# A change to a kernel

A Trainium2 kernel in Tile. Each change is traced through the code before it is run; then its result is given, and at the end why.

## The inputs

From the reference program:

~~~python
D_MODEL = 1024
BATCH = 1
SEQ = 1024
DEPTH = 1
CHUNK = 64
N_META = 16
HEAD_DIM = 64
Q_BLOCK = 128
POOL_WINDOWS = (2, 4, 8, 16)
N_POOL_GROUPS = 4
POOL_WIDTH = D_MODEL // 4
POOL_GROUP = POOL_WIDTH // N_POOL_GROUPS
FOX_HEADS = (3 * D_MODEL // 8) // HEAD_DIM
FOX_WIDTH = FOX_HEADS * HEAD_DIM
SB_HEADS = (3 * D_MODEL // 8) // HEAD_DIM
SB_WIDTH = SB_HEADS * HEAD_DIM
MIX_WIDTH = POOL_WIDTH + FOX_WIDTH + SB_WIDTH
IN_WIDTH = POOL_WIDTH + 3 * FOX_WIDTH + FOX_HEADS + 3 * SB_WIDTH
IN_SPLITS = (
    POOL_WIDTH,
    POOL_WIDTH + FOX_WIDTH,
    POOL_WIDTH + 2 * FOX_WIDTH,
    POOL_WIDTH + 3 * FOX_WIDTH,
    POOL_WIDTH + 3 * FOX_WIDTH + FOX_HEADS,
    POOL_WIDTH + 3 * FOX_WIDTH + FOX_HEADS + SB_WIDTH,
    POOL_WIDTH + 3 * FOX_WIDTH + FOX_HEADS + 2 * SB_WIDTH,
)
D_FF = ((8 * D_MODEL // 3 + 255) // 256) * 256
EPS = 1e-6
kernel_name = 'hymba_pool_fox_stickbreak_trunk'
_drawn_inputs = setup_inputs
def setup_inputs(seed: int = 0) -> dict:
    key = jax.random.key(seed)
    ks = jax.random.split(key, 15)
    f32 = jnp.float32
    n = jax.random.normal
    return {
        'x': n(ks[0], (BATCH, SEQ, D_MODEL), f32),
        'meta_tokens': n(ks[1], (N_META, D_MODEL), f32),
        'norm1': 1.0 + 0.05 * n(ks[2], (DEPTH, D_MODEL), f32),
        'w_in': n(ks[3], (DEPTH, D_MODEL, IN_WIDTH), f32) * D_MODEL ** -0.5,
        'forget_bias': jax.random.uniform(ks[4], (DEPTH, FOX_HEADS), f32, 1.0, 4.0),
        'pool_w': n(ks[5], (DEPTH, N_POOL_GROUPS, POOL_GROUP, POOL_GROUP), f32) * POOL_GROUP ** -0.5,
        'pool_scale': 1.0 + 0.1 * n(ks[6], (DEPTH, POOL_WIDTH), f32),
        'fox_out_gain': 1.0 + 0.05 * n(ks[7], (DEPTH, FOX_WIDTH), f32),
        'sb_out_gain': 1.0 + 0.05 * n(ks[8], (DEPTH, SB_WIDTH), f32),
        'w_out': n(ks[9], (DEPTH, MIX_WIDTH, D_MODEL), f32) * MIX_WIDTH ** -0.5,
        'norm2': 1.0 + 0.05 * n(ks[10], (DEPTH, D_MODEL), f32),
        'w_gate': n(ks[11], (DEPTH, D_MODEL, D_FF), f32) * D_MODEL ** -0.5,
        'w_up': n(ks[12], (DEPTH, D_MODEL, D_FF), f32) * D_MODEL ** -0.5,
        'w_down': n(ks[13], (DEPTH, D_FF, D_MODEL), f32) * D_FF ** -0.5,
        'final_norm': 1.0 + 0.05 * n(ks[14], (D_MODEL,), f32),
    }
def setup_inputs(seed=0):
    import zlib
    import numpy as np
    out = dict(_drawn_inputs(seed))
    spreads = {}
    factors = {}
    for name, (base, spread) in spreads.items():
        noise = np.random.default_rng([zlib.crc32(name.encode()), seed]).standard_normal(out[name].shape)
        drawn = base * np.exp(spread * noise) if base else spread * noise
        out[name] = __import__('jax').numpy.asarray(drawn.astype(out[name].dtype))
    for name, factor in factors.items():
        out[name] = (out[name] * factor).astype(out[name].dtype)
    return out
~~~

## The kernel

This version passes the check below.

~~~python
from contextlib import ExitStack
import concourse.bass as bass
import concourse.tile as tile
from concourse import mybir
from concourse.masks import make_identity
from concourse._compat import with_exitstack
F32 = mybir.dt.float32
F32R = mybir.dt.float32r
BF16 = mybir.dt.bfloat16
AF = mybir.ActivationFunctionType
ALU = mybir.AluOpType
PSUM = bass.MemoryType.PSUM
D = 1024
KD = 8
NM = 16
SEQ = 1024
L = NM + SEQ
NH = 6
FF = 22
EPS = 1e-6
NB = 9
T0 = 528
KPIECES = ((0, 264), (264, 264), (528, 512))
NEG = -1e30
@with_exitstack
def hymba_trunk(
    ctx: ExitStack,
    tc: tile.TileContext,
    xT: bass.AP,
    xtok: bass.AP,
    w_in: bass.AP,
    w_fl: bass.AP,
    fbias: bass.AP,
    pool_w: bass.AP,
    pool_scale: bass.AP,
    gains: bass.AP,
    w_out: bass.AP,
    norm1: bass.AP,
    norm2: bass.AP,
    w_gate: bass.AP,
    w_up: bass.AP,
    w_down: bass.AP,
    final_norm: bass.AP,
    out: bass.AP,
):
    nc = tc.nc
    V, S, G, PE = nc.vector, nc.scalar, nc.gpsimd, nc.tensor
    def pool(name, side=None, space=None, bufs=1):
        kw = {}
        if side is not None:
            kw["side"] = side
        if space is not None:
            kw["space"] = space
        return tc.tile_pool(name=name, bufs=bufs, reuse_waits="tile", **kw)
    uid = [0]
    def T(p, shape, dt, tag, bufs=1):
        uid[0] += 1
        return p.tile(list(shape), dt, tag=tag, bufs=bufs, name=f"{tag}_{uid[0]}")
    PAIRS = [((i >= 3), (2 + i - 3 if i >= 3 else 11 + i), 2 * (i % 3), (2 + i - 3 if i >= 3 else 5 + i))
             for i in (0, 3, 4, 5, 1, 2)]
    def zero_r(eng, ap):
        eng.memset(ap.bitcast(F32), 0.0)
    def hi_pool(o, i):
        G.tensor_scalar(o, i, 1.0, 0.0, ALU.mult, ALU.add)
    ps = ctx.enter_context(pool("ps", space=PSUM))
    cst = ctx.enter_context(pool("cst"))
    attn_stack = ExitStack()
    at = attn_stack.enter_context(pool("at"))
    hp_stack = ExitStack()
    hp = hp_stack.enter_context(pool("hp", side="right"))
    x0_stack = ExitStack()
    x0 = x0_stack.enter_context(pool("x0", side="right"))
    r1_stack = ExitStack()
    r1 = r1_stack.enter_context(pool("r1", side="right"))
    def mm(tag, shape, bufs):
        return T(ps, shape, F32, tag, bufs)
    MMB, SB_, OB = 2, 4, 2
    WB = 5
    S.preload_act_table_set("natural_log_exp_and_others")
    st_stack = ExitStack()
    sp_ = st_stack.enter_context(pool("st"))
    for tag, n in (("pt", 3), ("nt", 2), ("op", 2)):
        for _ in range(n):
            T(at, [128, 512], F32, tag, n)
    ident = cst.tile([128, 128], F32, name="ident")
    make_identity(nc, ident)
    identb = cst.tile([128, 128], BF16, name="identb")
    V.tensor_copy(identb, ident)
    n1 = cst.tile([128, KD], F32, name="n1")
    nc.scalar.dma_start(n1, norm1)
    n2 = cst.tile([128, KD], F32, name="n2")
    nc.scalar.dma_start(n2, norm2)
    gn = cst.tile([128, 6], F32, name="gn")
    nc.scalar.dma_start(gn, gains)
    psc = cst.tile([128, 2], F32, name="psc")
    nc.scalar.dma_start(psc, pool_scale)
    fb = cst.tile([6, 1], F32, name="fb")
    nc.scalar.dma_start(fb, fbias)
    epst = cst.tile([128, 1], F32, name="epst")
    V.memset(epst, EPS)
    mhalf = cst.tile([128, NB], F32, name="mhalf")
    V.memset(mhalf, -0.5)
    sel = cst.tile([128, NH], F32R, name="sel")
    tv = T(sp_, [128, NH], F32, "c0")
    G.memset(tv, 0.0)
    for sh in (0, 32):
        G.affine_select(tv, tv, pattern=[[-1, NH]], compare_op=ALU.not_equal,
                        fill=1.0, base=-sh, channel_multiplier=1)
    V.tensor_copy(sel, tv)
    cmask = []
    for strict in range(2):
        m = cst.tile([128, 128], BF16, name=f"cmask{strict}")
        tmp3 = T(sp_, [128, 128], F32, "c3")
        G.memset(tmp3, 0.0)
        G.affine_select(tmp3, tmp3, pattern=[[-1, 128]], compare_op=ALU.is_gt if strict else ALU.is_ge,
                        fill=NEG, base=0, channel_multiplier=1)
        V.tensor_copy(m, tmp3)
        cmask.append(m)
    hmean = cst.tile([128, 128], F32R, name="hmean")
    zero_r(V, hmean)
    tmp4 = T(sp_, [128, 128], F32, "c3")
    V.memset(tmp4, 1.0 / 64.0)
    V.tensor_copy(hmean[0:64, 0:64], tmp4[0:64, 0:64])
    V.tensor_copy(hmean[64:128, 64:128], tmp4[64:128, 64:128])
    ones = T(sp_, [128, 128], F32R, "ones")
    tmp5 = T(sp_, [128, 128], F32, "c3")
    V.memset(tmp5, 1.0)
    V.tensor_copy(ones, tmp5)
    def wpart(c, hf):
        raw = T(r1, [128, 2, 128], F32, "wr", 4)
        nc.sync.dma_start(raw, w_in[c, :, 2 * hf:2 * hf + 2, :])
        wh = T(r1, [128, 2, 128], F32R, "wh", WB)
        hi_pool(wh, raw)
        wl = T(r1, [128, 2, 128], F32R, "wl", WB)
        WPE[0].tensor_tensor(wl, raw, wh, ALU.subtract)
        return wh, wl
    WPE = [V]
    def wflat(parts):
        return [(parts[k // 2][0][:, k % 2, :], parts[k // 2][1][:, k % 2, :]) for k in range(KD)]
    def wload(c):
        return wflat([wpart(c, hf) for hf in range(4)])
    xs = {}
    def xhi(k, t0, n):
        if t0 < T0:
            return xs["h0", k // 2][:, k % 2, t0:t0 + n]
        return xs["h1", k // 2][:, k % 2, t0 - T0:t0 - T0 + n]
    def xlo(k, t0, n):
        if t0 < T0:
            return xs["l0", k][:, t0:t0 + n]
        return xs["l1", k // 2][:, k % 2, t0 - T0:t0 - T0 + n]
    first_q = [mm("o", [128, 512], OB) for _ in range(2)]
    first_k = [mm("s", [128, 512], SB_) for _ in range(3)]
    sums = [mm("s", [128, 512], SB_)] + [mm("mm", [128, 512], MMB) for _ in range(2)]
    C0 = PAIRS[0][1]
    acc = T(sp_, [128, L], F32, "acc")
    raws = {}
    def square(k):
        if k == 0:
            S.activation(acc, raws[k], AF.Square)
            return
        sq = T(sp_, [128, L], F32, "sq", 2)
        S.activation(sq, raws[k], AF.Square)
        (G if k in (1, 3, 5) else V).tensor_tensor(acc, acc, sq, ALU.add)
    for k in range(KD):
        raws[k] = T(sp_, [128, L], F32, "xr", 4)
        nc.sync.dma_start(raws[k], xT[:, k, :])
        if k % 2 == 0:
            wq = wpart(C0, k // 2)
            wk = wpart(C0 + 3, k // 2)
        if k % 2 == 0:
            xs["h0", k // 2] = T(x0, [128, 2, T0], F32R, "xa", 4)
            xs["h1", k // 2] = T(hp, [128, 2, 512], F32R, "x1", 8)
            xs["l1", k // 2] = T(hp, [128, 2, 512], F32R, "x1", 8)
        xs["l0", k] = T(x0, [128, T0], F32R, "xb", 8)
        for t0, n in ((0, T0), (T0, 512)):
            rw = raws[k][:, t0:t0 + n]
            S.activation(xhi(k, t0, n), rw, AF.Copy, scale=n1[:, k:k + 1])
            V.scalar_tensor_tensor(xlo(k, t0, n), rw, n1[:, k:k + 1], xhi(k, t0, n), ALU.mult, ALU.subtract)
        if k >= 2:
            square(k - 2)
        for ww, xx in ((0, xhi), (0, xlo), (1, xhi)):
            st, sp2 = k == 0 and (ww, xx) == (0, xhi), k == KD - 1 and ww == 1
            for j in range(2):
                PE.matmul(first_q[j], wq[ww][:, k % 2, :], xx(k, NM + 512 * j, 512),
                          start=st, stop=sp2)
            for i, (t0, n) in enumerate(KPIECES):
                PE.matmul(first_k[i][:, :n], wk[ww][:, k % 2, :], xx(k, t0, n), start=st, stop=sp2)
    square(KD - 2)
    square(KD - 1)
    sqh = T(sp_, [128, L], F32R, "sqh")
    S.copy(sqh, acc)
    sql = T(sp_, [128, L], F32R, "sq", 2)
    V.tensor_tensor(sql, acc, sqh, ALU.subtract)
    for i, (t0, n) in enumerate(KPIECES):
        PE.matmul(sums[i][:, :n], ones, sqh[:, t0:t0 + n], start=True, stop=False)
        PE.matmul(sums[i][:, :n], ones, sql[:, t0:t0 + n], start=False, stop=True)
    rbc = T(r1, [128, L], F32, "rbc")
    for i, (t0, n) in enumerate(KPIECES):
        S.activation(rbc[:, t0:t0 + n], sums[i][:, :n], AF.Ln, scale=1.0 / D, bias=epst[:, 0:1])
    for t0, n in KPIECES:
        S.activation(rbc[:, t0:t0 + n], rbc[:, t0:t0 + n], AF.Exp, scale=-0.5)
    csum = T(r1, [128, L], F32R, "csum")
    wfl = T(r1, [128, 112], F32R, "wfl")
    def forget_weights():
        flr = T(sp_, [128, KD, 6], F32, "flr")
        nc.sync.dma_start(flr, w_fl)
        zero_r(G, wfl)
        fv = flr.rearrange("p a b -> p (a b)")
        V.tensor_copy(wfl[:, 0:48], fv)
        V.tensor_tensor(wfl[:, 64:112], fv, wfl[:, 0:48], ALU.subtract)
        zero_r(G, csum)
    def forget_gates():
        fl = T(r1, [128, L], F32, "cb", 1)[0:6, :]
        e = T(ap_, [128, L], F32, "P", 4)[0:6, :]
        for t0, n in KPIECES:
            pf = mm("mm", [128, 512], MMB)
            i = 0
            for k in range(KD):
                for xx in (xhi, xlo):
                    PE.matmul(pf[0:70, :n], wfl[:, 6 * k:6 * k + 70], xx(k, t0, n), start=i == 0, stop=i == 15)
                    i += 1
            S.copy(fl[:, t0:t0 + n], pf[64:70, :n])
            V.tensor_tensor(fl[:, t0:t0 + n], pf[0:6, :n], fl[:, t0:t0 + n], ALU.add)
            yield 2.3
        G.tensor_tensor(fl, fl, rbc[0:6, :], ALU.mult)
        G.tensor_scalar(fl, fl, fb[:, 0:1], -1.0, ALU.add, ALU.mult)
        S.activation(e, fl, AF.Abs)
        S.activation(e, e, AF.Exp, scale=-1.0)
        S.activation(e, e, AF.Ln, bias=1.0)
        G.tensor_scalar(fl, fl, 0.0, None, ALU.max)
        G.tensor_tensor(e, fl, e, ALU.add)
        V.tensor_tensor_scan(fl, e, e, 0.0, ALU.add, ALU.max)
        hi_pool(csum[0:6, :], fl)
        G.tensor_tensor(csum[32:38, :], fl, csum[0:6, :], ALU.subtract)
    def proj_piece(w, t0, n, out_):
        p = mm("mm", [128, 512], MMB)
        out_.append(p)
        i = 0
        for k in range(KD):
            for ww, xx in ((0, xhi), (0, xlo), (1, xhi)):
                PE.matmul(p[:, :n], w[k][ww], xx(k, t0, n), start=i == 0, stop=i == 23)
                i += 1
            if k in (2, 5):
                yield 1.94 * n / 512
        yield 1.3 * n / 512
    class Pair:
        pass
    def new_queries(pr):
        pr.q1 = [[T(at, [128, 512], F32R, "q1", 6) for _ in range(2)][::-1] for _ in range(2)]
        pr.q2 = [[T(at, [128, 512], F32R, "q2", 6) for _ in range(2)][::-1] for _ in range(2)]
    def queries(pr, j, p):
        t = T(at, [128, 512], F32, "pt", 3)
        V.scalar_tensor_tensor(t, p, 0.125, rbc[:, NM + 512 * j:NM + 512 * j + 512], ALU.mult, ALU.mult)
        first = pr is prs[0]
        for h in range(2):
            a, b = 64 * h, 64 * (1 - h)
            hi, lo = pr.q1[h][j], pr.q2[h][j]
            zero_r(G, lo[b:b + 64, :])
            hi_pool(hi[a:a + 64, :], t[a:a + 64, :])
            S.copy(hi[b:b + 64, :], t[a:a + 64, :])
            (V if first or h else G).tensor_tensor(lo[a:a + 64, :], t[a:a + 64, :], hi[a:a + 64, :], ALU.subtract)
    def keys(pr, t0, n, p):
        t = T(at, [128, 512], F32, "pt", 3)
        V.tensor_tensor(t[:, :n], p[:, :n], rbc[:, t0:t0 + n], ALU.mult)
        for h in range(2):
            a, b = 64 * h, 64 * (1 - h)
            src = t[a:a + 64, :n]
            dh = pr.k1[h][a:a + 64, t0:t0 + n]
            dl = pr.k1[h][b:b + 64, t0:t0 + n]
            first = pr is prs[0]
            hi_pool(dh, src)
            (V if first else G).tensor_tensor(dl, src, dh, ALU.subtract)
    def values(pr, cv):
        w = wload(cv)
        pr.v = [T(at, [128, NB, 128], F32R, "v", 4) for _ in range(2)]
        for h in range(2):
            zero_r(G, pr.v[h][:, 0, :])
        todo = None
        def turn(t, b0, nb):
            tp = mm("mm", [128, 4, 128], MMB)
            c = 0
            for i in range(nb):
                m = NM if b0 + i == 0 else 128
                PE.transpose(tp[:m, i, :], t[:, c:c + m], ident)
                c += m
            for i0, rows, ni in (((0, NM, 1), (1, 128, 2)) if b0 == 0 else ((0, 128, nb),)):
                for h in range(2):
                    src = tp[:rows, i0:i0 + ni, 64 * h:64 * h + 64]
                    dh = pr.v[h][:rows, b0 + i0:b0 + i0 + ni, 64 * h:64 * h + 64]
                    dl = pr.v[h][:rows, b0 + i0:b0 + i0 + ni, 64 - 64 * h:128 - 64 * h]
                    S.copy(dh, src)
                    V.tensor_tensor(dl, src, dh, ALU.subtract)
        for t0, n, b0, nb in ((0, NM + 256, 0, 3), (NM + 256, 256, 3, 2), (T0, 512, 5, 4)):
            o = []
            yield from proj_piece(w, t0, n, o)
            t = T(at, [128, 512], F32, "pt", 3)
            V.tensor_tensor(t[:, :n], o[0][:, :n], rbc[:, t0:t0 + n], ALU.mult)
            if todo is not None:
                turn(*todo)
                yield 0.5
            todo = (t, b0, nb)
        turn(*todo)
        yield 0.5
    def new_keys(pr):
        pr.k1 = [T(at, [128, L], F32R, "k1", 4) for _ in range(2)]
    def project(pr, c):
        WPE[0] = G
        w = wload(c + 3)
        new_keys(pr)
        for t0, n in KPIECES:
            o = []
            yield from proj_piece(w, t0, n, o)
            keys(pr, t0, n, o[0])
        w = wload(c)
        new_queries(pr)
        for j in (1, 0):
            o = []
            yield from proj_piece(w, NM + 512 * j, 512, o)
            queries(pr, j, o[0])
        yield from values(pr, c + 6)
    def project_first(pr, c):
        forget_weights()
        new_queries(pr)
        for j in (1, 0):
            queries(pr, j, first_q[j])
        new_keys(pr)
        for i, (t0, n) in enumerate(KPIECES):
            keys(pr, t0, n, first_k[i])
        for _ in values(pr, c + 6):
            pass
    def head_out(po, h, op):
        n = op.shape[1]
        a, b = 64 * h, 64 * (1 - h)
        t = T(at, [128, 512], F32, "nt", 2)
        S.copy(t[a:a + 64, :n], po[b:b + 64, :])
        V.tensor_tensor(op[a:a + 64, :], po[a:a + 64, :], t[a:a + 64, :n], ALU.add)
    def head_norm(op, gi, yt, last=False):
        hi = S.copy if last else hi_pool
        sq = T(at, [128, 512], F32, "nt", 2)
        S.activation(sq, op, AF.Square)
        sh = T(ap_, [128, 512], F32R, "ph", 3) if last else T(at, [128, 512], F32R, "pt", 3)
        hi(sh, sq)
        sl = T(at, [128, 512], F32R, "nt", 2)
        V.tensor_tensor(sl, sq, sh, ALU.subtract)
        pm = mm("o", [128, 512], OB)
        PE.matmul(pm, hmean, sh, start=True, stop=False)
        PE.matmul(pm, hmean, sl, start=False, stop=True)
        f = T(at, [128, 512], F32, "nt", 2)
        S.activation(f, pm, AF.Ln, bias=epst[:, 0:1])
        S.activation(f, f, AF.Exp, scale=-0.5)
        V.scalar_tensor_tensor(yt, op, gn[:, gi:gi + 1], f, ALU.mult, ALU.mult)
    def pieces(i):
        nk = NM + 128 * (i + 1)
        npc = -(-nk // 512)
        wd = -(-nk // npc)
        wd += wd % 2
        return nk, [(k0, min(nk, k0 + wd)) for k0 in range(0, nk, wd)]
    def scores(pr, h, t, ii, k0, k1, nk, strict):
        n = k1 - k0
        qc = slice(256 * (t % 2) + 128 * ii, 256 * (t % 2) + 128 * ii + 128)
        s = mm("s", [128, 512], SB_)
        PE.matmul(s[:, :n], pr.q1[h][t // 2][:, qc], pr.k1[h][:, k0:k1], start=True, stop=False,
                  skip_group_check=True)
        PE.matmul(s[:, :n], pr.q2[h][t // 2][:, qc], pr.k1[h][:, k0:k1], start=False,
                  stop=k1 < nk, skip_group_check=True)
        if k1 == nk:
            PE.matmul(s[:, n - 128:n], identb, cmask[strict], start=False, stop=True, skip_group_check=True)
        return s[:, :n]
    FGS = 4
    DEEP = (1, 1, 1, 1, 2, 2, 3, 3)
    SBM, SBR = 6, {0: (0, 1, 3, 4), 4: (), 5: (0, 2, 4)}
    sb_count = [0]
    def sb_scores(pr, h, t, _):
        pr.pt = []
        for ii in range(2):
            nk, pcs = pieces(2 * t + ii)
            if t > 1 or pr is not prs[5]:
                P = T(ap_, [128, L], F32, "P", 4)
            elif ii == 0:
                both = T(ap_, [128, L], F32, "P", 4)
                P = both[:, :NM + 128 * (2 * t + 1)]
            else:
                P = both[:, L - nk:]
            prev = None
            for k0, k1 in reversed(pcs):
                n = k1 - k0
                s = scores(pr, h, t, ii, k0, k1, nk, 1)
                e = T(ap_, [128, 512], F32, "e", 3)[:, :n]
                r = T(ap_, [128, 512], F32, "r", 3)[:, :n]
                S.activation(e, s, AF.Abs)
                on_dve = sb_count[0] % SBM in SBR[prs.index(pr)]
                sb_count[0] += 1
                if not on_dve:
                    S.activation(r, s, AF.Relu)
                S.activation(e, e, AF.Exp, scale=-1.0)
                S.activation(e, e, AF.Ln, bias=1.0)
                if on_dve:
                    V.scalar_tensor_tensor(e, s, 0.0, e, ALU.max, ALU.add)
                V.tensor_tensor_scan(r[:, ::-1], e[:, ::-1], (e if on_dve else r)[:, ::-1],
                                     0.0 if prev is None else prev[:, 0:1], ALU.add, ALU.max if on_dve else ALU.add)
                V.tensor_tensor(P[:, k0:k1], s, r, ALU.subtract)
                prev = r
            S.activation(P[:, :nk], P[:, :nk], AF.Exp)
            pr.pt.append(P)
            yield 2.6 * nk / 512
    def fox_bias(hd):
        cb = T(r1, [128, L], F32, "cb", 1)
        for t0, n in KPIECES:
            p = mm("s", [128, 512], SB_)
            PE.matmul(p[:, :n], sel[:, hd:hd + 1].to_broadcast([128, 128]), csum[:, t0:t0 + n], start=True, stop=True)
            S.copy(cb[:, t0:t0 + n], p[:, :n])
        return cb
    def fox_scores(pr, h, t, cb):
        pr.pt = []
        for ii in range(2):
            nk, pcs = pieces(2 * t + ii)
            P = T(ap_, [128, L], F32, "P", 4)
            mx = T(ap_, [128, 3], F32, "mx", 4)
            for pc, (k0, k1) in enumerate(pcs):
                s = scores(pr, h, t, ii, k0, k1, nk, 0)
                V.tensor_tensor_reduce(P[:, k0:k1], s, cb[:, k0:k1], 1.0,
                                       -3e38 if pc == 0 else mx[:, pc - 1:pc], ALU.add, ALU.max,
                                       mx[:, pc:pc + 1])
            st = T(ap_, [128, 3], F32, "fs", 4)
            V.tensor_scalar(st[:, 0:1], mx[:, len(pcs) - 1:len(pcs)], -1.0, None, ALU.mult)
            S.activation(P[:, :nk], P[:, :nk], AF.Exp, bias=st[:, 0:1], accum_out=st[:, 1:2])
            V.reciprocal(st[:, 2:3], st[:, 1:2])
            V.tensor_scalar(P[:, :nk], P[:, :nk], st[:, 2:3], None, ALU.mult)
            pr.pt.append(P)
            yield 1.2 * nk / 512
    def weighted(pr, h, t, ptiles, po):
        nkb = 2 * t + 3
        def av(kb, xs, c, first):
            for ix, x in enumerate(xs):
                PE.matmul(po[:, c:256], pr.v[h][:, kb, :], x, start=first and ix == 0,
                          stop=(kb == nkb - 1 and ix == 1), skip_group_check=True)
        tp = mm("s", [128, 512], SB_)
        for ii in range(2):
            PE.transpose(tp[:, 128 * ii:128 * ii + 128], ptiles[ii][:, 0:128], ident)
        ph = T(ap_, [128, 512], F32R, "ph", 3)
        pl = T(ap_, [128, 512], F32R, "pl", 3)
        S.copy(ph[:, :256], tp[:, :256])
        V.tensor_tensor(pl[:, :256], tp[:, :256], ph[:, :256], ALU.subtract)
        av(0, (ph[:, :256], pl[:, :256]), 0, True)
        kbs = list(range(1, nkb))
        for g in range(0, len(kbs), 2):
            pair = kbs[g:g + 2]
            tp = mm("s", [128, 2, 2, 128], SB_)
            for gi, kb in enumerate(pair):
                kc = slice(NM + 128 * (kb - 1), NM + 128 * kb)
                for ii in range(2):
                    if kb <= 2 * t + ii + 1:
                        PE.transpose(tp[:, gi, ii, :], ptiles[ii][:, kc], ident)
            ph = T(ap_, [128, 512], F32R, "ph", 3)
            pl = T(ap_, [128, 512], F32R, "pl", 3)
            tpf = tp.rearrange("p a b c -> p (a b c)")
            rngs = [(0, 256), (384, 512)] if pair[1] == nkb - 1 else [(0, 512)]
            for a, b in rngs:
                S.copy(ph[:, a:b], tpf[:, a:b])
                V.tensor_tensor(pl[:, a:b], tpf[:, a:b], ph[:, a:b], ALU.subtract)
            for gi, kb in enumerate(pair):
                c = 128 if kb == nkb - 1 else 0
                av(kb, (ph[:, 256 * gi + c:256 * gi + 256], pl[:, 256 * gi + c:256 * gi + 256]), c, False)
            yield 0.5
    def attention():
        pend = []
        cb = None
        ops = None
        def back(p, h, t, pts):
            fox, _, hd, c = PAIRS[p]
            po = mm("o", [128, 256], OB)
            yield from weighted(prs[p], h, t, pts, po)
            j, tt = t // 2, t % 2
            head_out(po, h, ops[j][:, 256 * tt:256 * tt + 256])
            if h == 1 and tt == 0:
                yo = T(at, [128, 512], F32, "nt", 2)
                head_norm(ops[j], c - 2, yo, p == 5 and j == 0)
                if p < 5:
                    nc.scalar.dma_start(ysd[c][:, 512 * j:512 * j + 512], yo)
                else:
                    yh, yl = [T(at, [128, 512], F32R, "q1", 6) if j else T(x0, [128, T0], F32R, "xb", 8)[:, :512]
                              for _ in range(2)]
                    (hi_pool if j else S.copy)(yh, yo)
                    V.tensor_tensor(yl, yo, yh, ALU.subtract)
                    last_y[j] = (yh, yl)
                    if j == 1:
                        yield None
            yield 0.5
        for p in range(6):
            fox, _, hd, c = PAIRS[p]
            if p:
                yield None
            if p == 5:
                seq = [(h, t) for t in (3, 2, 1, 0) for h in range(2)]
            else:
                seq = [(h, t) for h in range(2) for t in (3, 2, 1, 0)]
            for i, (h, t) in enumerate(seq):
                if fox and t == 3:
                    cb = fox_bias(hd + h)
                yield from (fox_scores if fox else sb_scores)(prs[p], h, t, cb)
                cur = (p, h, t, prs[p].pt)
                if i == 0:
                    while pend:
                        yield from back(*pend.pop(0))
                    ops = [T(at, [128, 512], F32, "op", 2) for _ in range(2)]
                pend.append(cur)
                while len(pend) > (DEEP[i] if p == 5 else 1):
                    yield from back(*pend.pop(0))
        while pend:
            yield from back(*pend.pop(0))
    def pool_pieces(ci):
        w = wload(ci)
        pw = T(ap_, [128, 512], F32, "e", 3)[:, :128]
        V.memset(pw, 0.0)
        for g in range(2):
            nc.sync.dma_start(pw[64 * g:64 * g + 64, 64 * g:64 * g + 64], pool_w[2 * ci + g])
        pwh = T(ap_, [128, 128], F32R, "pwh")
        S.copy(pwh, pw)
        pwl = T(ap_, [128, 128], F32R, "pwl")
        V.tensor_tensor(pwl, pw, pwh, ALU.subtract)
        late = []
        def mix(s0, n, dh, dl):
            p = mm("mm", [128, 512], MMB)
            PE.matmul(p[:, :n], pwh, dh[:, :n], start=True, stop=False)
            PE.matmul(p[:, :n], pwh, dl[:, :n], start=False, stop=False)
            PE.matmul(p[:, :n], pwl, dh[:, :n], start=False, stop=True)
            yo = T(ap_, [128, 512], F32, "e", 3)
            S.activation(yo[:, :n], p[:, :n], AF.Copy, scale=psc[:, ci:ci + 1])
            nc.scalar.dma_start(ysd[ci][:, s0:s0 + n], yo[:, :n])
        last = T(ap_, [128, NM], F32, "last")
        for t0, m in ((0, 264), (248, 280), (512, 272), (768, 272)):
            c0 = NM if t0 else 0
            o = []
            yield from proj_piece(w, t0 + c0, m - c0, o)
            u = T(at, [128, 512], F32, "pt", 3)
            if t0:
                G.tensor_copy(u[:, :NM], last)
            V.tensor_tensor(u[:, c0:m], o[0][:, :m - c0], rbc[:, t0 + c0:t0 + m], ALU.mult)
            if t0 + m < L:
                last = T(ap_, [128, NM], F32, "last")
                G.tensor_copy(last, u[:, m - NM:m])
            lv = []
            cur = u
            for lev in range(4 if ci else 2):
                sft = 1 << lev
                st = 2 * sft - 1
                nx = T(ap_, [128, 512], F32, "e", 3)
                lo = 64 if lev == (3 if ci else 1) else 0
                V.tensor_tensor(nx[lo:128, st:m], cur[lo:128, st:m], cur[lo:128, st - sft:m - sft], ALU.add)
                cur = nx
                lv.append(nx)
            n = m - NM
            dd = T(ap_, [128, 512], F32, "r", 3)
            for g in range(2):
                win = 2 << (2 * ci + g)
                r = slice(64 * g, 64 * g + 64)
                V.scalar_tensor_tensor(dd[r, :n], lv[-2 + g][r, NM:m], 1.0 / win, u[r, NM:m],
                                       ALU.mult, ALU.subtract)
            dh = T(ap_, [128, 512], F32R, "r", 3)
            hi_pool(dh[:, :n], dd[:, :n])
            dl = T(ap_, [128, 512], F32R, "r", 3)
            V.tensor_tensor(dl[:, :n], dd[:, :n], dh[:, :n], ALU.subtract)
            while late:
                mix(*late.pop())
            late.append((t0, n, dh, dl))
            yield 0.5
        while late:
            mix(*late.pop())
        yield 0.5
    def split_weights(g, c):
        wp, tag = (x0, "xa") if g % 2 == 0 else (regions["wo"], "wa")
        wh = T(wp, [128, D + 32 * (g % 2 == 0)], F32R, tag, 4)[:, :D]
        wl = T(wp, [128, D + 32 * (g % 2 == 0)], F32R, tag, 4)[:, :D]
        if g == 0:
            for q in range(4):
                raw = T(r1, [128, 2, 128], F32, "wr", 4).rearrange("p a b -> p (a b)")
                qs = slice(256 * q, 256 * q + 256)
                nc.sync.dma_start(raw, w_out[128 * c:128 * c + 128, qs])
                hi_pool(wh[:, qs], raw)
                G.tensor_tensor(wl[:, qs], raw, wh[:, qs], ALU.subtract)
        else:
            for q in range(2):
                raw = T(regions["wo"], [128, 512], F32, "wor", 2)
                qs = slice(512 * q, 512 * q + 512)
                nc.sync.dma_start(raw, w_out[128 * c:128 * c + 128, qs])
                hi_pool(wh[:, qs], raw)
                G.tensor_tensor(wl[:, qs], raw, wh[:, qs], ALU.subtract)
        return wh, wl
    def split_y(c, j):
        raw = T(x0, [128, T0], F32, "xb", 8)[:, :512] if regions["wo"] is None else T(regions["wo"], [128, 512], F32, "yr", 3)
        nc.sync.dma_start(raw, ysd[c][:, 512 * j:512 * j + 512])
        yh = T(x0, [128, T0], F32R, "xb", 8)[:, :512]
        hi_pool(yh, raw)
        yl = T(x0, [128, T0], F32R, "xb", 8)[:, :512]
        G.tensor_tensor(yl, raw, yh, ALU.subtract)
        return yh, yl
    def out_block(b, tb, yy, ws):
        ts_ = slice(128 * tb, 128 * tb + 128)
        for dh in range(2):
            ds = slice(512 * dh, 512 * dh + 512)
            p = mm("mm", [128, 512], MMB)
            i = 0
            for (yh, yl), (wh, wl) in zip(yy, ws):
                for y_, w_ in ((yh, wh), (yh, wl), (yl, wh)):
                    PE.matmul(p, y_[:, ts_], w_[:, ds], start=i == 0, stop=i == 3 * len(ws) - 1)
                    i += 1
            V.tensor_tensor(h[b][:, ds], p, h[b][:, ds], ALU.add)
            yield 0.65 * len(ws)
    def out_load(g, j):
        if g not in wts:
            wts[g] = [split_weights(g, c) for c in OGROUPS[g]]
        return [last_y[j] if c == PAIRS[5][3] else split_y(c, j) for c in OGROUPS[g]]
    def out_part(g, j, yy=None):
        if yy is None:
            yy = out_load(g, j)
        for tb in range(4):
            yield from out_block(4 * j + tb, tb, yy, wts[g])
    def out_last(j):
        step = out_part(len(OGROUPS) - 1, j, ylast[j])
        for tb in range(4):
            b = 4 * j + tb
            next(step)
            next(step)
            hs = T(x0, [128, D + 32], F32, "xa", 4)[:, :D]
            S.activation(hs, h[b], AF.Square, accum_out=ssq2[:, b:b + 1])
            if j:
                S.activation(r2[:, b:b + 1], ssq2[:, b:b + 1], AF.Ln, scale=1.0 / D, bias=epst[:, 0:1])
                S.activation(r2[:, b:b + 1], r2[:, b:b + 1], AF.Exp, scale=-0.5)
            else:
                G.tensor_scalar(r2[:, b:b + 1], ssq2[:, b:b + 1], 1.0 / D, EPS, ALU.mult, ALU.add)
                G.tensor_tensor(r2[:, b:b + 1], r2[:, b:b + 1], mhalf[:, 0:1], ALU.pow)
            S.activation(hs, h[b], AF.Copy, scale=r2[:, b:b + 1])
            nc.sync.dma_start(hsd[b], h[b])
            hss[b] = hs
            yield 1.3
    def turn_block(b):
        j, tb = b // 4, b % 4
        for g in range(2):
            tp = mm("s", [128, 4, 128], SB_) if j else mm("o", [128, 4, 128], OB)
            for k in range(4):
                PE.transpose(tp[:, k, :], hss[b][:, 128 * (4 * g + k):128 * (4 * g + k) + 128], ident)
            V.tensor_tensor(bf[g, j][:, :, 128 * tb:128 * tb + 128], tp,
                            n2[:, 4 * g:4 * g + 4].unsqueeze(2).to_broadcast([128, 4, 128]), ALU.mult)
    def split_block(b):
        j, ts_ = b // 4, slice(128 * (b % 4), 128 * (b % 4) + 128)
        for g in range(2):
            S.copy(bs[g, j][0][:, :, ts_], bf[g, j][:, :, ts_])
            V.tensor_tensor(bs[g, j][1][:, :, ts_], bf[g, j][:, :, ts_], bs[g, j][0][:, :, ts_], ALU.subtract)
    OGROUPS = ((5, 2), (3, 4), (0, 1), (6, 7))
    wts, bf, bs, hss, last_y = {}, {}, {}, {}, {}
    dpool = ctx.enter_context(tc.tile_pool(name="dp", bufs=1, space=bass.MemoryType.DRAM))
    ysd = {c: dpool.tile([128, SEQ], F32, name=f"ysd{c}") for c in range(8)}
    hsd = [dpool.tile([128, D], F32, name=f"hsd{b}") for b in range(8)]
    gsd = [dpool.tile([128, SEQ], F32, name=f"gsd{c}") for c in range(FF)]
    ssq2 = cst.tile([128, 8], F32, name="ssq2")
    r2 = cst.tile([128, 8], F32, name="r2")
    prs = [Pair() for _ in range(6)]
    class Stream:
        def __init__(self, g, boost=0):
            self.g, self.at, self.on, self.boost = g, 0.0, True, boost
        def step(self):
            try:
                with tc.high_priority(offset=self.boost):
                    c = next(self.g)
                if c is None:
                    return False
                self.at += c
            except StopIteration:
                self.on = False
            return True
        def finish(self):
            while self.on:
                self.step()
    def interleave(a, at_, f, ft):
        f0, a0 = f.at, a.at
        while a.on:
            if f.on and f.at - f0 < ft and (f.at - f0) * at_ <= (a.at - a0) * ft:
                f.step()
            elif not a.step():
                break
        while f.on and f.at - f0 < ft:
            f.step()
    def chain(*gs):
        for g in gs:
            yield from g
    def after(g, n, s):
        for i, c in enumerate(g):
            yield c
            if i == n:
                yield from s
    regions = {"wo": None}
    h = {}
    def open_out():
        first = out_load(0, 1)
        for b in (4, 5, 6, 7, 0, 1, 2, 3):
            h[b] = T(hp, [128, D], F32, "x1", 8)
            nc.sync.dma_start(h[b], xtok[NM + 128 * b:NM + 128 * b + 128, :])
        r1_stack.close()
        wos.enter_context(x0_stack.pop_all())
        regions["wo"] = wos.enter_context(pool("wo", side="right"))
        yield from out_part(0, 1, first)
    wos = ExitStack()
    project_first(prs[0], PAIRS[0][1])
    st_stack.close()
    at_stack = ExitStack()
    ap_ = at_stack.enter_context(pool("ap"))
    def filler():
        for p in range(1, 6):
            gen = project(prs[p], PAIRS[p][1])
            if p == 1:
                gen = after(gen, FGS, forget_gates())
            for ci in range(2):
                if p == POOLS[ci]:
                    yield from pool_pieces(ci)
            yield from gen
        yield from open_out()
        for g, j in ((0, 0), (1, 1), (1, 0), (2, 1), (2, 0)):
            yield from out_part(g, j)
    SBC, FOXC = 65.0, 38.0
    PC, UC = 32.6, 12.0
    AHEAD, X4, X5, X6 = 12.0, 20.0, 43.0, 12.0
    BOOST = 300
    POOLS = (2, 4)
    GOALS = (PC + 8, PC + 4, PC, PC + UC, PC - AHEAD + X4, X5)
    att, f = Stream(attention(), BOOST), Stream(filler())
    goal = AHEAD
    for p in range(6):
        goal += GOALS[p]
        interleave(att, FOXC if PAIRS[p][0] else SBC * (0.7 if p == 5 else 1), f, goal - f.at)
    f.finish()
    g = len(OGROUPS) - 1
    ylast = {1: out_load(g, 1)}
    y6 = split_y(OGROUPS[g][0], 0)
    f = Stream(out_last(1))
    interleave(att, SBC * 0.3, f, X6)
    f.finish()
    ylast[0] = [y6, last_y[0]]
    at_stack.close()
    attn_stack.close()
    wp = ctx.enter_context(pool("wp"))
    e1 = ctx.enter_context(pool("e1"))
    e2_stack = ExitStack()
    e2 = e2_stack.enter_context(pool("e2"))
    HB = [128, 4, 512]
    def split_quarter(a):
        wh = T(wp, [128, 4, 128], F32R, "wh", 8)
        S.copy(wh, a)
        wl = T(wp, [128, 4, 128], F32R, "wl", 8)
        V.tensor_tensor(wl, a, wh, ALU.subtract)
        return wh, wl
    def raw_chunk(src, c, p, tag, bufs):
        raw = T(p, [128, KD, 128], F32, tag, bufs)
        nc.sync.dma_start(raw, src[c])
        return raw[:, 0:4, :], raw[:, 4:8, :]
    def product(p, ws, xs_, first):
        i = 0
        for k in range(4):
            for ww, xx in ((0, 0), (0, 1), (1, 0)):
                PE.matmul(p, ws[ww][:, k, :], xs_[xx][:, k, :], start=first and i == 0, stop=i == 11,
                          skip_group_check=True)
                i += 1
    for _ in range(3):
        T(wp, [128, 512], F32, "sg", 3)
    for g in range(2):
        bf[g, 1] = T(e2, HB, F32, "f", 4)
        bs[g, 1] = [T(e1, HB, F32R, "s", 4) for _ in range(2)]
    for b in range(4, 8):
        turn_block(b)
        split_block(b)
    PAIR0 = (0, 1)
    with tc.high_priority(offset=0):
        dw = {(c, m): [split_quarter(a) for a in raw_chunk((w_gate, w_up)[m], c, wp, "raw", 3)]
              for c in PAIR0 for m in range(2)}
    for _ in out_last(0):
        pass
    for g in range(2):
        bf[g, 0] = T(e2, HB, F32, "f", 4)
    for b in range(4):
        turn_block(b)
    wos.close()
    hp_stack.close()
    rt_stack = ExitStack()
    rt = rt_stack.enter_context(pool("rt", side="right"))
    def parts(p, tag, bufs, a):
        hi, lo = [T(p, HB, F32R, tag, bufs) for _ in range(2)]
        S.copy(hi, a)
        V.tensor_tensor(lo, a, hi, ALU.subtract)
        return hi, lo
    def store(c, j, g):
        nc.scalar.dma_start(gsd[c][:, 512 * j:512 * j + 512], g)
    def direct(c, j):
        gu = []
        for m in range(2):
            p = mm("s", [128, 512], SB_)
            for kh in range(2):
                product(p, dw[c, m][kh], bs[kh, j], kh == 0)
            if m == 0:
                sg = T(wp, [128, 512], F32, "sg", 3)
                S.activation(sg, p, AF.Silu)
            else:
                V.tensor_tensor(sg, sg, p, ALU.mult)
        store(c, j, sg)
    t3f = T(rt, HB, F32, "t", 10)
    G.tensor_tensor(t3f, bf[1, 1], bf[0, 1], ALU.subtract)
    t3 = parts(rt, "t", 10, t3f)
    for g in range(2):
        bs[g, 0] = [T(rt, HB, F32R, "t", 10) for _ in range(2)]
    for b in range(4):
        split_block(b)
    for c in PAIR0:
        direct(c, 1)
    G.tensor_tensor(bf[0, 1], bf[0, 1], bf[0, 0], ALU.subtract)
    t1 = parts(rt, "t", 10, bf[0, 1])
    G.tensor_tensor(bf[1, 1], bf[1, 1], bf[0, 1], ALU.subtract)
    t2 = parts(rt, "t", 10, bf[1, 1])
    G.tensor_tensor(bf[1, 0], bf[1, 0], bf[1, 1], ALU.subtract)
    t4 = parts(e1, "s", 4, bf[1, 0])
    for c in PAIR0:
        direct(c, 0)
    e2_stack.close()
    po_stack = ExitStack()
    po = po_stack.enter_context(pool("po"))
    for _ in range(10):
        T(po, [128, 512], F32, "cg", 10)
    for _ in range(4):
        T(po, [128, 512], F32, "tmp", 4)
    def strassen(src, c0):
        a00, a01 = raw_chunk(src, c0, wp, "raw", 3)
        a10, a11 = raw_chunk(src, c0 + 1, po, "raw", 2)
        def comb(x, y):
            t = T(po, [128, 4, 128], F32, "ss", 3)
            G.tensor_tensor(t, x, y, ALU.subtract)
            return t
        p, r, q = mm("mm", [128, 512], MMB), mm("s", [128, 512], SB_), mm("s", [128, 512], SB_)
        def tmp(x, y):
            t = T(po, [128, 512], F32, "tmp", 4)
            V.tensor_tensor(t, x, y, ALU.add)
            return t
        def result(x, y):
            t = T(po, [128, 512], F32, "cg", 10)
            V.tensor_tensor(t, x, y, ALU.add)
            return t
        w1 = split_quarter(a00)
        s1 = T(po, [128, 4, 128], F32, "ss", 3)
        G.tensor_tensor(s1, a10, a11, ALU.add)
        s2 = comb(s1, a00)
        w6 = split_quarter(s2)
        product(p, w1, bs[0, 0], True)
        u1 = T(po, [128, 512], F32, "tmp", 4)
        S.copy(u1, p)
        product(r, w6, t2, True)
        u2 = tmp(r, u1)
        w5 = split_quarter(s1)
        product(q, w5, t1, True)
        w7 = split_quarter(comb(a00, a10))
        product(r, w7, t3, False)
        u3 = tmp(r, u1)
        c11 = result(q, u3)
        w2 = split_quarter(a01)
        product(p, w2, bs[1, 0], False)
        w4 = split_quarter(a11)
        product(r, w4, t4, False)
        c10 = result(r, u1)
        w3 = split_quarter(comb(a01, s2))
        product(q, w3, bs[1, 1], False)
        c01 = result(q, u2)
        return {(0, 0): p, (1, 0): c10, (0, 1): c01, (1, 1): c11}
    for c0 in range(2, FF, 2):
        gate = strassen(w_gate, c0)
        for key, x in gate.items():
            if key == (0, 0):
                gate[key] = T(po, [128, 512], F32, "cg", 10)
            S.activation(gate[key], x, AF.Silu)
        up = strassen(w_up, c0)
        for key, x in up.items():
            g = gate[key]
            (V if key == (0, 0) else G).tensor_tensor(g, g, x, ALU.mult)
            store(c0 + key[0], key[1], g)
    po_stack.close()
    rt_stack.close()
    dn = ctx.enter_context(pool("dn", side="right"))
    fnb = T(dn, [128, D], F32, "fnb")
    half = T(dn, [128, 2], F32, "half")
    nc.sync.dma_start(fnb, final_norm.to_broadcast([128, D]))
    OUTB = 4
    def hidden(c, j):
        raw = T(wp, [128, 512], F32, "sg", 3)
        nc.sync.dma_start(raw, gsd[c][:, 512 * j:512 * j + 512])
        gh, gl = [T(wp, [128, 512], F32R, t, 8) for t in ("wh", "wl")]
        S.copy(gh, raw)
        V.tensor_tensor(gl, raw, gh, ALU.subtract)
        raw = T(wp, [128, D], F32, "raw", 3)
        nc.sync.dma_start(raw, w_down[128 * c:128 * c + 128, :])
        dw_ = []
        for dh in range(2):
            ds = slice(512 * dh, 512 * dh + 512)
            wh, wl = [T(wp, [128, 512], F32R, t, 8) for t in ("wh", "wl")]
            S.copy(wh, raw[:, ds])
            V.tensor_tensor(wl, raw[:, ds], wh, ALU.subtract)
            dw_.append((wh, wl))
        return (gh, gl), dw_
    def finish(b, ps_):
        hb = T(dn, [128, D], F32, "h", 4)
        nc.sync.dma_start(hb, hsd[b])
        for dh in range(2):
            ds = slice(512 * dh, 512 * dh + 512)
            V.tensor_tensor(hb[:, ds], ps_[dh], hb[:, ds], ALU.add)
            if b == 3:
                sc = T(dn, [128, 512], F32, "fq", OUTB)
                S.activation(sc, hb[:, ds], AF.Square, scale=D ** -0.5, accum_out=half[:, dh:dh + 1])
        rb = r2[:, b:b + 1]
        if b == 3:
            V.tensor_scalar(rb, half[:, 0:1], half[:, 1:2], EPS, ALU.add, ALU.add)
        else:
            sc = T(dn, [128, D], F32, "fq", OUTB)
            S.activation(sc, hb, AF.Square, scale=D ** -0.5, accum_out=ssq2[:, b:b + 1])
            V.tensor_scalar(rb, ssq2[:, b:b + 1], EPS, None, ALU.add)
        G.tensor_tensor(rb, rb, mhalf[:, 0:1], ALU.pow)
        ot = T(dn, [128, D], F32, "fq", OUTB)
        cut = D // 2 if b == 3 else D
        for d0 in range(0, D, cut):
            ds = slice(d0, d0 + cut)
            V.scalar_tensor_tensor(ot[:, ds], hb[:, ds], rb, fnb[:, ds], ALU.mult, ALU.mult)
            (nc.scalar if d0 else nc.sync).dma_start(out[128 * b:128 * b + 128, ds], ot[:, ds])
    for j in (1, 0):
        banks = {}
        for i in range(8):
            tag, bufs = (("s", SB_), ("s", SB_), ("s", SB_), ("s", SB_), ("mm", MMB), ("mm", MMB), ("o", OB), ("o", OB))[i]
            banks[i // 2, i % 2] = mm(tag, [128, 512], bufs)
        def add(c, hid, tb, dh):
            gg, dw_ = hid
            for gi, wi in ((0, 0), (0, 1), (1, 0)):
                PE.matmul(banks[tb, dh], gg[gi][:, 128 * tb:128 * tb + 128], dw_[dh][wi],
                          start=c == 0 and (gi, wi) == (0, 0), stop=c == FF - 1 and gi == 1, skip_group_check=True)
        for c in range(FF - 2):
            hid = hidden(c, j)
            for tb in range(4):
                for dh in range(2):
                    add(c, hid, tb, dh)
        hids = [(c, hidden(c, j)) for c in range(FF - 2, FF)]
        for tb in range(4):
            for dh in range(2):
                for c, hid in hids:
                    add(c, hid, tb, dh)
            finish(4 * j + tb, [banks[tb, 0], banks[tb, 1]])
def kernel(x, meta_tokens, norm1, w_in, forget_bias, pool_w, pool_scale, fox_out_gain, sb_out_gain,
           w_out, norm2, w_gate, w_up, w_down, final_norm):
    import numpy as np
    import concourse.bacc as bacc
    from concourse.bass_utils import run_bass_kernel_spmd
    a = {k: np.asarray(v) for k, v in dict(
        x=x, meta=meta_tokens, n1=norm1, win=w_in, fb=forget_bias, pw=pool_w, psc=pool_scale, fg=fox_out_gain,
        sg=sb_out_gain, wo=w_out, n2=norm2, wg=w_gate, wu=w_up, wd=w_down, fn=final_norm).items()}
    hrow = np.concatenate([a["meta"], a["x"][0]], axis=0)
    win = a["win"][0]
    wmain = np.concatenate([win[:, :1408], win[:, 1414:]], axis=1)
    def tiled(w):
        return w.reshape(KD, 128, -1, 128).transpose(2, 1, 0, 3)
    def cols(v):
        return v.reshape(-1, 128).T
    host = [
        ("xT", hrow.T.reshape(KD, 128, L).transpose(1, 0, 2)),
        ("xtok", hrow),
        ("w_in", tiled(wmain)),
        ("w_fl", win[:, 1408:1414].reshape(KD, 128, 6).transpose(1, 0, 2)),
        ("fbias", a["fb"][0].reshape(6, 1)),
        ("pool_w", a["pw"][0]),
        ("pool_scale", cols(a["psc"][0])),
        ("gains", np.concatenate([cols(a["fg"][0]), cols(a["sg"][0])], axis=1)),
        ("w_out", a["wo"][0]),
        ("norm1", cols(a["n1"][0])),
        ("norm2", cols(a["n2"][0])),
        ("w_gate", tiled(a["wg"][0])),
        ("w_up", tiled(a["wu"][0])),
        ("w_down", a["wd"][0]),
        ("final_norm", a["fn"].reshape(1, D)),
    ]
    nc = bacc.Bacc("TRN2", target_bir_lowering=False, num_devices=1)
    arrays, args = {}, []
    for name, arr in host:
        arr = np.ascontiguousarray(arr)
        arrays[f"in_{name}"] = arr
        args.append(nc.dram_tensor(f"in_{name}", arr.shape, mybir.dt.from_np(arr.dtype), kind="ExternalInput").ap())
    o = nc.dram_tensor("out_0", (SEQ, D), F32, kind="ExternalOutput").ap()
    with tile.TileContext(nc, schedule_with_timeline_sim=True) as tc:
        hymba_trunk(tc, *args, o)
    r = run_bass_kernel_spmd(nc, [arrays], core_ids=[0])
    return r.results[0]["out_0"].reshape(1, SEQ, D)
~~~

## The check

Each version is built for the chip and then run in the instruction-level simulator with its race detector on. The run must end, and the outputs must be finite and agree with the reference within bounds. A version can fail by a data race, a semaphore race, a deadlock, NaN or inf, wrong values, a read of memory that it has not written, or a refusal by the build. The simulator fills memory that was never written with NaN and refuses most reads of bytes that still belong to an earlier tile. Tile gives a tile its slot at its first write; tiles of one tag take their slots in the order in which the code first writes them, while other ready work may be reordered; a deadlock over slots is found when the kernel is built. The race detector takes semaphore waits and drains, with what follows from them, as order. Queue order serves between TensorE's matmuls and transposes, except in the row-tile case below; on another engine it does not order a compute instruction's write after an earlier compute instruction's read, whatever the distance. It also counts as data races, when nothing orders them, two engines on one PSUM bank and 32-partition quadrant, reads included; two matmuls from different row tiles of one tiling mode into one bank and quadrant; and two Pool instructions in which different Q7 cores both read or both write the same 16 partitions, the cores being counted from each operand's start partition. A wait on an engine's compute instruction covers its earlier compute instructions. Most reads of SBUF or PSUM bytes last written under another tensor's name are refused, padding included.

## Change 1, to the kernel above

~~~diff
--- before.py
+++ after.py
@@ -787,7 +787,7 @@
         V.tensor_tensor(lo, a, hi, ALU.subtract)
         return hi, lo
     def store(c, j, g):
-        nc.scalar.dma_start(gsd[c][:, 512 * j:512 * j + 512], g)
+        nc.sync.dma_start(gsd[c][:, 512 * j:512 * j + 512], g)
     def direct(c, j):
         gu = []
         for m in range(2):
@@ -800,20 +800,20 @@
             else:
                 V.tensor_tensor(sg, sg, p, ALU.mult)
         store(c, j, sg)
-    t3f = T(rt, HB, F32, "t", 10)
-    G.tensor_tensor(t3f, bf[1, 1], bf[0, 1], ALU.subtract)
-    t3 = parts(rt, "t", 10, t3f)
     for g in range(2):
         bs[g, 0] = [T(rt, HB, F32R, "t", 10) for _ in range(2)]
     for b in range(4):
         split_block(b)
     for c in PAIR0:
         direct(c, 1)
+    t3f = T(rt, HB, F32, "t", 10)
+    G.tensor_tensor(t3f, bf[1, 1], bf[0, 1], ALU.subtract)
     G.tensor_tensor(bf[0, 1], bf[0, 1], bf[0, 0], ALU.subtract)
     t1 = parts(rt, "t", 10, bf[0, 1])
     G.tensor_tensor(bf[1, 1], bf[1, 1], bf[0, 1], ALU.subtract)
     t2 = parts(rt, "t", 10, bf[1, 1])
     G.tensor_tensor(bf[1, 0], bf[1, 0], bf[1, 1], ALU.subtract)
+    t3 = parts(rt, "t", 10, t3f)
     t4 = parts(e1, "s", 4, bf[1, 0])
     for c in PAIR0:
         direct(c, 0)
~~~

### Trace

1. The hunks.
   - `store` moves its DMA from `nc.scalar` to `nc.sync`. It touches `gsd[c]` and the source tiles of tags "sg" and "cg".
   - The allocation and write of `t3f` (pool `rt`, tag "t", 10 bufs) move from before the `bs[g, 0]` tiles to after `direct(c, 1)`.
   - `t3 = parts(rt, "t", 10, t3f)` moves from directly behind `t3f` to after `t2` and the last subtraction. Tag "t" again. Shapes `HB` stay the same.

2. The store. Source and `gsd` are both F32, so there is no cast, and the Trainium skill lists SP as a legal HWDGE issuer for plain copies. `hidden` reads `gsd[c]` later with `nc.sync.dma_start(raw, gsd[c]...)`. One queue does not order a read after a write, but `gsd` comes from a DRAM tile pool, so the dependency is tracked and waited on by semaphore. Could a store on the sync queue block a load that the store needs? In `direct(c, 1)` the store's source `sg` needs `dw` and `bs[kh, 1]`. The `dw` loads are written earlier. In `strassen`, the loads of one pair stand before that pair's stores. No cycle arises in written order.

3. Values of the moved arithmetic. `t3f` = `bf[1, 1] - bf[0, 1]`. It now stands after `direct(c, 1)`, which reads `bs[kh, 1]` and not `bf`. It still stands before `G.tensor_tensor(bf[0, 1], bf[0, 1], bf[0, 0], ...)`, the first overwrite. `split_block(b)` for b in 0..3 only reads `bf[g, 0]`. So `t3f` keeps its value, and `parts` later reads the same tile. Numbers are unaffected.

4. Slots of tag "t", before the change, in order of first write: `t3f` (1), `t3` hi and lo (2, 3), `bs[0, 0]` and `bs[1, 0]` pairs (4 to 7), `t1` (8, 9), `t2` hi (10), `t2` lo (11). The eleventh tile needs a free slot. The last reader of `t3f` is the subtraction that writes `t3` lo, long before and independent of `t2` lo. So its slot comes free and 10 suffice.

5. Slots after the change, in order of first write:
   - `bs[0, 0]` hi, lo and `bs[1, 0]` hi, lo: 1 to 4, in `split_block(0)`.
   - `t3f`: 5.
   - `t1` hi, lo: 6, 7.
   - `t2` hi, lo: 8, 9.
   - `t3` hi: 10, by `S.copy(hi, a)`.
   - `t3` lo: 11, by `V.tensor_tensor(lo, a, hi, ALU.subtract)`.
   
   Which of the ten can be free when the eleventh is first written?

6. Each holder in turn.
   - `t3f`: its accessors are the G subtraction, `S.copy(hi, a)` and `V.tensor_tensor(lo, a, hi, ...)` with a = `t3f`. The last is the very instruction that gives lo its slot. The release of `t3f` depends on all accessors, so it comes after that instruction.
   - `t3` hi: read by the same instruction, then by `product(r, w7, t3, False)` in every `strassen`.
   - `bs[0, 0]`: read in `direct(c, 0)` and in `product(p, w1, bs[0, 0], True)` of each `strassen`, through the last call (`c0` = 20, `w_up`).
   - `bs[1, 0]`: read by `product(p, w2, bs[1, 0], False)`, likewise to the last call.
   - `t1`: `product(q, w5, t1, True)`, to the last call.
   - `t2`: `product(r, w6...)`, written `product(r, w6, t2, True)`, to the last call.
   
   None of these ends early.

7. Could the late readers run before `t3` lo is written? The first `strassen` (`c0` = 2) already reads `t3` lo: `product` uses `xs_[1]`. Its results go into PSUM `r`, then `c10` and `c11`. The last `strassen` needs the banks "s" and "mm", whose tiles are first written in code order and freed only when earlier ones are consumed. `r` of the first call cannot be released before `product(r, w7, t3, False)`. With 4 "s" banks and two tiles per call, the third call's `p`/`r`/`q` cannot get past it. So the last reads of `bs[0, 0]`, `t1` and `t2` stand behind `t3` lo, and lo stands behind a release of one of them: a cycle.

8. Could lo obtain an earlier place by reordering? Tiles of one tag are first written in code order, so lo is eleventh on every schedule. The four `bs` tiles also keep their long reads, whatever the order. Peak need is 11 with `t3f` alive, against 10.

9. Remaining place: tag "s" in `e1`, 4 bufs. `bs[0, 1]` and `bs[1, 1]` hold four. `t4` takes two, freed by `bs[0, 1]` after `direct(c, 1)`, which has no later reader. `direct(c, 1)` stands before the blocked tile, and this tag is unaffected.

10. Weighing. Values, dtypes and DRAM order hold. The slot cycle on tag "t" is certain on every schedule, and it is met while the kernel is built, before any run. The forecast is a deadlock over slots: `t3` lo waits for a slot that only its own writer, or the end of the `strassen` loop, can release.

Verdict before the run: it deadlocks (chance of passing: 3 in 100).

### Result

The version deadlocked.

~~~text
DeadlockException: Deadlock detected!
Tile t_2041_8337 (needed by I-8339, InstTensorTensor from kernel.py::787) is waiting for a slot of tag 't' of pool 'rt' (bufs=10); all of that tag's slots are held by t_2025_8195, t_2026_8196, t_2027_8197, t_2028_8198, t_2035_8323, t_2036_8326, t_2037_8327, t_2038_8331, t_2039_8332, t_2040_8336.
Tile raw_2212_9196 (needed by I-9197, InstDMACopy from kernel.py::753) is waiting for a slot of tag 'raw' of pool 'wp' (bufs=3); all of that tag's slots are held by raw_2123_8761, raw_2153_8905, raw_2182_9052.
Tile raw_2183_9054 (needed by I-9055, InstDMACopy from kernel.py::753) is waiting for a slot of tag 'raw' of pool 'po' (bufs=2); all of that tag's slots are held by raw_2124_8763, raw_2154_8907.
Tile ss_2148_8880 (needed by I-8881, InstTensorTensor from kernel.py::832) is waiting for a slot of tag 'ss' of pool 'po' (bufs=3); all of that tag's slots are held by ss_2130_8772, ss_2131_8774, ss_2138_8824.
Tile wh_2132_8776 (needed by I-8777, InstTensorCopy from kernel.py::747) is waiting for a slot of tag 'wh' of pool 'wp' (bufs=8); all of that tag's slots are held by wh_2080_8535, wh_2086_8571, wh_2090_8591, wh_2110_8679, wh_2114_8699, wh_2116_8715, wh_2120_8735, wh_2128_8768.
Tile mm_2125_8765 (needed by I-8780, InstMatmult from kernel.py::759) is waiting for a slot of tag 'mm' of pool 'ps' (bufs=2); all of that tag's slots are held by mm_2066_8474, mm_2096_8618.
If the tiles on a line above must be live at the same time, raise bufs= for their tag or give some of them another tag.
  line 985, in kernel: with tile.TileContext(nc, schedule_with_timeline_sim=True) as tc:
~~~

## Trying a fix

Steps 5 and 6 found it: `t_2041_8337` is `t3` lo, eleventh on tag 't' with bufs=10, while its own operand `t3f` (`t_2035_8323`) holds a slot. `t3` must be split before `t2`; that place keeps `t3f` and the split behind `direct(c, 1)` and costs no eleventh buffer.

~~~diff
--- before.py
+++ after.py
@@ -812,7 +812,7 @@
     t1 = parts(rt, "t", 10, bf[0, 1])
     G.tensor_tensor(bf[1, 1], bf[1, 1], bf[0, 1], ALU.subtract)
+    t3 = parts(rt, "t", 10, t3f)
     t2 = parts(rt, "t", 10, bf[1, 1])
     G.tensor_tensor(bf[1, 0], bf[1, 0], bf[1, 1], ALU.subtract)
-    t3 = parts(rt, "t", 10, t3f)
     t4 = parts(e1, "s", 4, bf[1, 0])
     for c in PAIR0:
~~~

First writes on tag "t" become four `bs` tiles, `t3f`, two of `t1`, two of `t3`, then `t2` hi as tenth and `t2` lo as eleventh. Both readers of `t3f` precede `t2` lo and need nothing from it, so its slot comes free. Space and values stay the same. The remaining risk is a second fault behind the first, chiefly from the stores on the sync queue; Tile tracks `gsd`, so it weighs little. Chance of passing: 92 in 100.

The patched version passed the check.

The run confirms that splitting `t3` before `t2` cures the fault, in the simulator only, not on a chip. It gives up the place of the `t3` split behind `t2`; the later `t3f` and the sync store stay. "`t3` must be split before `t2`" is too strong: the code shows another place, untested: `t3f` on tag "s" of `e1`, where `bs[0, 1]` frees two slots after `direct(c, 1)` and `t4` can follow.

## Why change 1 failed

The deciding rules are that first writes within a tag follow code order, and that a slot is released only after all accessors of its tile; both come from the way Tile hands out slots. In the passing kernel `t3f` and `t3` were written first on the tag, so `t3f` had no reader left when `t2` lo, the eleventh tile, needed its slot.

On a chip. The build stops while the instructions are being ordered, so no program exists and nothing reaches a chip.

The trace in hindsight. Steps 5 and 6 decided it. In step 7 the count of "s" banks covers `r` and `q` of the third call. Its `p` comes from "mm", with 2 slots and one tile per call, and it waits there, as the message on `mm_2125_8765` shows. Step 2's moved store stands unchanged in the patched version, which settles that doubt for the simulator.

To carry over. When a block that first writes tiles of a shared tag is moved, list that tag's first writes in the new order, and check that each tile beyond `bufs` finds a holder none of whose accessors is the waiting instruction itself or work that depends on it.
